# A change to a kernel

A Trainium2 kernel in Tile. Each change is traced through the code before it is run; then its result is given, and at the end why.

## The inputs

From the reference program:

~~~python
D_MODEL = 1024
BATCH = 1
SEQ = 128
DEPTH = 2
DEC_BATCH = 1
DEC_SEQ = 512
PAST_LEN = 128
GRID_W = 64
HEAD_DIM = 64
SSM_WIDTH = D_MODEL // 4
SSM_GROUP_CH = 16
SSM_GROUPS = SSM_WIDTH // SSM_GROUP_CH
SSM_STATE = 64
NA_HEADS = (D_MODEL // 4) // HEAD_DIM
NA_WIDTH = NA_HEADS * HEAD_DIM
NA_WIN_R = 8
NA_WIN_C = 16
NA_QCB = 16
NA_KCB = NA_QCB + NA_WIN_C
NA_NCB = GRID_W // NA_QCB
GQA_HEADS = (D_MODEL // 2) // HEAD_DIM
GQA_KV_HEADS = 2
GQA_REP = GQA_HEADS // GQA_KV_HEADS
GQA_WIDTH = GQA_HEADS * HEAD_DIM
GQA_KV_WIDTH = GQA_KV_HEADS * HEAD_DIM
MIX_WIDTH = SSM_WIDTH + NA_WIDTH + GQA_WIDTH
IN_WIDTH = SSM_WIDTH + 3 * NA_WIDTH + GQA_WIDTH + 2 * GQA_KV_WIDTH
D_FF = ((8 * D_MODEL + 3 * 256 - 1) // (3 * 256)) * 256
ROPE_THETA = 10000.0
Q_BLOCK = 128
LN_EPS = 1e-6
RMS_EPS = 1e-6
DEEPNORM_ALPHA = (2 * DEPTH) ** 0.25
DEEPNORM_BETA = (8 * DEPTH) ** -0.25
kernel_name = 'hybrid_s5_natten_gqa_diffusion_step'
~~~

The reference program's inputs, by name, type and shape:

~~~text
x_prompt: float32 [1, 128, 1024]
x_sample: float32 [1, 512, 1024]
c: float32 [1, 1024]
cache_na_k: float32 [1, 2, 128, 4, 64]
cache_na_v: float32 [1, 2, 128, 4, 64]
cache_gqa_k: float32 [1, 2, 128, 2, 64]
cache_gqa_v: float32 [1, 2, 128, 2, 64]
state_ssm_re: float32 [1, 2, 2, 16, 64]
state_ssm_im: float32 [1, 2, 2, 16, 64]
c_ctx: float32 [1024]
w_ada: float32 [2, 1024, 6144]
b_ada: float32 [2, 6144]
w_in: float32 [2, 1024, 1792]
w_out: float32 [2, 1024, 1024]
q_norm_g: float32 [2, 64]
k_norm_g: float32 [2, 64]
na_bias: float32 [2, 4, 15, 31]
ssm_lam_re: float32 [2, 2, 16, 64]
ssm_lam_im: float32 [2, 2, 16, 64]
ssm_log_dt: float32 [2, 2, 16]
ssm_b_re: float32 [2, 2, 16, 64, 16]
ssm_b_im: float32 [2, 2, 16, 64, 16]
ssm_c_re: float32 [2, 2, 16, 16, 64]
ssm_c_im: float32 [2, 2, 16, 16, 64]
ssm_d: float32 [2, 256]
w_ssm_glu: float32 [2, 256, 256]
ln1_g: float32 [2, 1024]
ln1_b: float32 [2, 1024]
ln2_g: float32 [2, 1024]
ln2_b: float32 [2, 1024]
w_ffn_in: float32 [2, 1024, 5632]
w_ffn_out: float32 [2, 2816, 1024]
~~~

## The kernel

This version passes the check below. Parts that the changes do not touch are left out, as marked.

~~~python
import math
import numpy as np
import concourse.bass as bass
import concourse.tile as tile
from concourse import mybir
F32 = mybir.dt.float32
F32R = mybir.dt.float32r
I32 = mybir.dt.int32
AF = mybir.ActivationFunctionType
ALU = mybir.AluOpType
AX = mybir.AxisListType
L = 2
D = 1024
NT = 5
KD = 8
# ... lines 16 to 26 left out
KCS = (0, 8, 24, 32)
NEG = -1.0e38
SLAB = 640
# ... lines 30 to 35 left out
_PROMPT, _SAMPLE = _perm()
def _shape_constants():
    ident = np.eye(128, dtype=np.float32)
# ... lines 39 to 58 left out
    return dict(ident=ident, rope=rope, eye16=eye16, namask=namask)
def _na_geometry():
    drs, dcs, vs = [], [], []
    for cb in (0, 1, 3):
        q = _SAMPLE[cb * 128:(cb + 1) * 128]
        k0 = KCS[cb] * 8
        k = _SAMPLE[k0:k0 + 256]
# ... lines 66 to 78 left out
def _prepare(inp):
    g = {k: np.asarray(v) for k, v in inp.items()}
    A = _shape_constants()
    xp = g["x_prompt"][0][_PROMPT]
    xs = g["x_sample"][0][_SAMPLE]
    A["x"] = np.concatenate([xp, xs], 0).reshape(NT, 128, D)
    cond = np.stack([g["c_ctx"], g["c"][0]], 0)
    A["cond"] = cond.reshape(2, KD, 128).transpose(2, 1, 0)
    A["w_ada"] = g["w_ada"]
# ... lines 88 to 93 left out
    A["w_in"] = w.reshape(L, 7, KD, 128, 256).transpose(0, 1, 3, 2, 4)
    A["w_out"] = g["w_out"].reshape(L, 2, 2, 2, 128, 2, 512).transpose(0, 1, 5, 2, 4, 3, 6)
    w = g["w_ffn_in"].reshape(L, KD, 128, 2, NFF, 128)
# ... lines 97 to 99 left out
        A[n] = g[n]
# ... lines 101 to 109 left out
    ldt = np.broadcast_to(g["ssm_log_dt"][..., None], (L, 2, 16, 64))
    par = [g["ssm_lam_re"], g["ssm_lam_im"], ldt, g["state_ssm_re"][0], g["state_ssm_im"][0]]
    par = [_state_layout(a) for a in par]
    bc = [g["ssm_b_re"], g["ssm_b_im"], g["ssm_c_re"].transpose(0, 1, 2, 4, 3), g["ssm_c_im"].transpose(0, 1, 2, 4, 3)]
    bc = [_state_layout(a).reshape(L, 128, 256) for a in bc]
    A["ssm_par"] = np.concatenate(par + bc, 2)
    A["ssm_d"] = g["ssm_d"].reshape(L, 16, 16).transpose(0, 2, 1)
    A["w_glu"] = g["w_ssm_glu"].reshape(L, 2, 128, 256).transpose(0, 2, 1, 3)
    return {k: np.ascontiguousarray(v) for k, v in A.items()}
_OUT_SHAPES = dict(y=(NT, 128, D), na_k=(L, 128, 256), na_v=(L, 128, 256), g_k=(L, 128, 128), g_v=(L, 128, 128),
                   st=(L, 128, 2, 16))
def _collect(r):
    ip, isv = np.argsort(_PROMPT), np.argsort(_SAMPLE)
    y = np.asarray(r["y"]).reshape(NTOK, D)
# ... lines 124 to 126 left out
    st = np.asarray(r["st"]).reshape(L, 2, 64, 2, 8, 2)
    st = st.transpose(3, 0, 5, 4, 1, 2).reshape(2, 1, L, 2, 16, 64)
    return (yp, ys, kv(r["na_k"], 4), kv(r["na_v"], 4), kv(r["g_k"], 2), kv(r["g_v"], 2), st[0], st[1])
class Build:
    NRAW = 3
    NW = 7
    SIZES = dict(b5=1280, xs=640, ys=768, k4=1024, ev=512, zt=512)
    BUFS = dict(b5=6, xs=8, ys=4, k4=10, ev=4, zt=2)
# ... lines 135 to 141 stand in the diff
    MODV = ((3,), (0, 2, 3), (1, 2, 3))
    def __init__(self, tc, I, O):
        self.tc, self.nc, self.I, self.O = tc, tc.nc, I, O
        self.n = 0
    def nm(self, s):
        self.n += 1
        return f"{s}_{self.n}"
    def big(self, tag, n=None, dt=F32):
# ... lines 150 to 152 left out
    def xs(self, dt=F32, n=SLAB):
        return self.big("xs", n, dt)
# ... lines 155 to 158 left out
    def ev(self, dt=F32, n=512):
        return self.big("ev", n, dt)
    def zt(self, n=512):
        return self.big("zt", n)
    def small(self, n, dt=F32, tag=None, bufs=None):
        return self.smallp.tile([128, n], dt, name=self.nm("sm"), tag=tag or f"sm{n}", bufs=bufs)
    def psT(self):
        return self.psp.tile([128, 512], F32, name=self.nm("psT"), tag="T", bufs=2)
    def psM(self):
        return self.psp.tile([128, 512], F32, name=self.nm("psM"), tag="M", bufs=2)
    def psS(self):
        return self.psp.tile([128, 2, 512], F32, name=self.nm("psS"), tag="S", bufs=2)
# ... lines 171 to 179 left out
    def inv_sqrt(self, o, v):
        self.nc.gpsimd.tensor_tensor(out=o, in0=v, in1=self.mhalf.broadcast_to([128, v.shape[1]]), op=ALU.pow)
    def stats(self, x):
        V = self.nc.vector
# ... lines 184 to 190 left out
        V.tensor_scalar(out=h, in0=v, scalar1=EPS, scalar2=None, op0=ALU.add)
        self.inv_sqrt(r, h)
        V.tensor_scalar(out=m, in0=m, scalar1=-1.0, scalar2=None, op0=ALU.mult)
        return m, r, t
    def stats_of(self, x, sums, junk, tag):
        V = self.nc.vector
        m, q, q1, t, r = self.columns(tag, 5, 4)
        if len(sums) == 2:
            V.tensor_scalar(out=m, in0=sums[0], scalar1=sums[1], scalar2=-1.0 / D, op0=ALU.add, op1=ALU.mult)
        else:
            V.tensor_scalar(out=m, in0=sums[0], scalar1=-1.0 / D, scalar2=None, op0=ALU.mult)
        n = D // len(junk)
        for i, o in enumerate(junk):
# ... lines 204 to 206 left out
        V.tensor_scalar(out=q, in0=q, scalar1=1.0 / D, scalar2=EPS, op0=ALU.mult, op1=ALU.add)
        self.inv_sqrt(r, q)
        return m, r, t
    def normalise(self, x, outs, stats=None, vec=()):
        m, r, b = stats or self.stats(x)
        self.nc.vector.tensor_tensor(out=b, in0=m, in1=r, op=ALU.mult)
        for i in range(2):
            xi = x[:, i * 512:(i + 1) * 512]
            if i in vec:
# ... lines 216 to 221 left out
    def split(self, src, hi, lo, lo_eng=None):
        nc = self.nc
        nc.scalar.copy(hi, src)
        (lo_eng or nc.vector).tensor_tensor(out=lo, in0=src, in1=hi.bitcast(F32), op=ALU.subtract)
    def evac(self, i, out, in_):
        if i % 2 == 0:
            self.nc.vector.tensor_copy(out, in_)
        else:
            self.nc.scalar.copy(out, in_)
    def wload(self, src, lo_eng=None):
        nc = self.nc
        raw = self.wp.tile([128, 1024], F32, name=self.nm("wr"), tag="wr", bufs=self.NRAW)
        n = math.prod(src.shape[1:])
        rv = raw[:, 0:n]
# ... lines 236 to 238 left out
        return [self.wsplit(raw[:, c:c + 512], lo_eng) for c in range(0, n, 512)]
    def wsplit(self, src, lo_eng=None):
        hi, lo = [self.wp.tile([128, 512], F32R, name=self.nm(t), tag=t, bufs=self.NW) for t in ("wh", "wl")]
# ... lines 242 to 245 left out
        nc.tensor.matmul(ps, lhsT=ah, rhs=bh, start=first, stop=False)
        nc.tensor.matmul(ps, lhsT=ah, rhs=bl, start=False, stop=False)
        nc.tensor.matmul(ps, lhsT=al, rhs=bh, start=False, stop=last)
    def setup(self):
        nc, I = self.nc, self.I
# ... lines 251 to 255 left out
        self.condT = load("condT", [128, KD, 2], I["cond"])
        self.silc = c.tile([128, KD, 32], F32, name="silc")
        nc.vector.memset(self.silc, 0.0)
        nc.scalar.activation(self.silc[:, :, 0:2], self.condT, AF.Silu)
        self.ident = load("ident", [128, 128], I["ident"])
# ... lines 261 to 263 left out
    def setup_more(self):
        nc, I = self.nc, self.I
# ... lines 266 to 271 left out
        raw = self.zt(384)
        nc.sync.dma_start(raw, I["namask"])
        nc.scalar.copy(self.mask, raw)
    def ada_begin(self, l):
        nc, I = self.nc, self.I
        bcol = self.smallp.tile([128, 48], F32, name=self.nm("bcol"), tag="bcol", bufs=2)
        nc.sync.dma_start(bcol, I["b_ada_c"][l])
# ... lines 279 to 309 stand in the diff
        got = pt.rearrange("p (j r) -> p j r", j=4)[:, :, 0:2]
        bc = bcol[:, vec * 8 + half * 4:vec * 8 + half * 4 + 4].unsqueeze(2).broadcast_to([128, 4, 2])
        if vec in (1, 4):
# ... lines 313 to 326 stand in the diff
        return t
    def mod_T(self, xn, i, modc, v0, vec, halves=(0, 1)):
        nc = self.nc
        cd = 0 if i == 0 else 1
        for half in halves:
            pt = self.psT()
            for j in range(4):
                nc.tensor.transpose(pt[:, j * 128:(j + 1) * 128], xn[half][:, j * 128:(j + 1) * 128], self.ident)
            for j in range(4):
                k = half * 4 + j
                o, p = xn[half][:, j * 128:(j + 1) * 128], pt[:, j * 128:(j + 1) * 128]
                sc, sh = modc[:, v0 + 1, k, cd:cd + 1], modc[:, v0, k, cd:cd + 1]
                if j in vec:
# ... lines 340 to 342 left out
            yield half, xn[half]
    def ssm_tables(self, l, nxt, eng, side):
        nc, I = self.nc, self.I
        V, S, G = nc.vector, nc.scalar, nc.gpsimd
# ... lines 347 to 376 left out
        c2 = float(np.float32(np.round((two_pi - c1) * 2.0 ** 20) / 2.0 ** 20))
# ... lines 378 to 382 left out
        V.scalar_tensor_tensor(out=y, in0=kf, scalar=-c1, in1=ai, op0=ALU.mult, op1=ALU.add)
        V.scalar_tensor_tensor(out=y, in0=kf, scalar=-c2, in1=y, op0=ALU.mult, op1=ALU.add)
        V.scalar_tensor_tensor(out=y, in0=kf, scalar=-c3, in1=y, op0=ALU.mult, op1=ALU.add)
        y = ts(y, 3.1415925, ALU.min, -3.1415925, ALU.max, o=y)
        ya = sm()
        V.scalar_tensor_tensor(out=ya, in0=y, scalar=-1.0, in1=y, op0=ALU.mult, op1=ALU.max)
# ... lines 389 to 391 left out
        self.function(AF.Silu if side else AF.Exp, cs[:, 0:1])
# ... lines 393 to 399 left out
        for base, n in ((1, 1), (2, 2), (4, 4)):
            a_r, a_i = pwr[:, 1:1 + n, :], pwi[:, 1:1 + n, :]
            b_r = pwr[:, base:base + 1, :].broadcast_to([128, n, 16])
            b_i = pwi[:, base:base + 1, :].broadcast_to([128, n, 16])
# ... lines 404 to 411 left out
        lam8 = self.smallp.tile([128, 2, 16], F32, name=self.nm("lam8"), tag="lam8", bufs=1)
# ... lines 413 to 425 left out
        T = nxt["T"] = dict(
# ... lines 427 to 430 left out
            lam8=lam8, r8=self.smallp.tile([128, 16], F32, name=self.nm("r8"), tag="r8", bufs=1), h0=self.smallp.tile([128, 32], F32, name=self.nm("h0"), tag="h0", bufs=1))
        V.tensor_copy(T["h0"], par[:, 48:80])
        V.tensor_copy(T["r8"], r8)
        yield
        ec, es = self.k4().rearrange("p (a e) -> p a e", a=16), self.k4().rearrange("p (a e) -> p a e", a=16)
        sr, si = cs, sn
        for _ in range(3):
# ... lines 438 to 446 left out
        for m in range(6):
            n = 1 << m
            br = sr.unsqueeze(2).broadcast_to([128, 16, n])
            bi = si.unsqueeze(2).broadcast_to([128, 16, n])
            q1 = self.ev().rearrange("p (a e) -> p a e", a=16)[:, :, 0:n]
# ... lines 452 to 458 left out
            if m < 5:
# ... lines 460 to 465 left out
                if side and m in (2, 3, 4):
                    yield
        for w, t in ((0, ec), (1, es)):
            for d in range(2):
                v = t.rearrange("p (a d) e -> p a d e", d=2)[:, :, d, :]
                o_s, o_p = (16, 0) if d == 0 else (0, 64)
                dst = T["R"][:, :, w, d, :].rearrange("a p e -> p a e")
                wq.dma_start(dst[:, :, o_s:o_s + 64], v)
                wq.dma_start(dst[:, :, o_p:o_p + 16], v[:, :, 0:16])
        yield
# ... lines 476 to 484 left out
        fr = cfr.unsqueeze(2).broadcast_to([128, 16, 16])
        fi = cfi.unsqueeze(2).broadcast_to([128, 16, 16])
# ... lines 487 to 494 left out
        for hf in range(2):
            ps_ = slice(64 * hf, 64 * hf + 64)
            S.copy(cb[ps_, :, :, 16 * hf:16 * hf + 16], cc[ps_])
        pws = []
        for lo in range(2):
            pw = nb[:, 512 + 256 * lo:768 + 256 * lo].rearrange("p (w a k) -> p w a k", w=2, a=16)
            for w, src in ((0, pwr), (1, pwi)):
                v = src.rearrange("p k (a d) -> p d a k", d=2)[:, :, :, lo:lo + 8]
                o = pw[:, w].rearrange("p (a d) k -> p d a k", d=2)
                S.copy(o[:, 0], v[:, 0])
                S.copy(o[:, 1], v[:, 1, :, ::-1])
            pws.append(pw)
        def tmp(n=512):
            return self.ev(n=n)
        def powtab(wv, pw, h, sign, e):
            a = slice(4 * h, 4 * h + 4)
            out = []
            both = None if side else self.k4()
            for w in range(2):
                o = self.ev() if side else both[:, w * 512:w * 512 + 512]
                o, q = [x.rearrange("p (a k c) -> p a k c", a=4, k=8) for x in (o, tmp())]
                for x, dst in ((0, o), (1, q)):
                    e.tensor_tensor(out=dst, in0=pw[:, x, a].unsqueeze(3).broadcast_to([128, 4, 8, 16]),
                                    in1=wv[:, w ^ x, a].unsqueeze(2).broadcast_to([128, 4, 8, 16]), op=ALU.mult)
# ... lines 519 to 521 left out
        for h in range(4):
# ... lines 523 to 526 left out
            for pr in range(2):
                for d in range(2):
                    c0 = (pr * 2 + d) * 32
# ... lines 530 to 566 left out
    def ssm(self, l, zu, T, out):
        nc, I = self.nc, self.I
        V, S, G = nc.vector, nc.scalar, nc.gpsimd
# ... lines 570 to 661 left out
        nxt = front(0)
        yield
        sx = None
        for pair in range(NPAIR):
            cur = nxt
            vt = turn(*cur)
            if pair + 1 < NPAIR:
                nxt = front(pair + 1)
# ... lines 670 to 678 left out
        V.tensor_tensor(out=st, in0=l8, in1=s_r.unsqueeze(1).broadcast_to([128, 2, 16]), op=ALU.mult)
        V.tensor_tensor(out=q, in0=l8[:, 1], in1=s_i, op=ALU.mult)
        V.tensor_tensor(out=st[:, 0], in0=st[:, 0], in1=q, op=ALU.subtract)
        V.tensor_tensor(out=q, in0=l8[:, 0], in1=s_i, op=ALU.mult)
        V.tensor_tensor(out=st[:, 1], in0=st[:, 1], in1=q, op=ALU.add)
        V.tensor_tensor(out=st, in0=st, in1=fs[:, 1].rearrange("p w a d -> p w (a d)"), op=ALU.add)
# ... lines 685 to 717 left out
        V = nc.vector
        m = self.small(4, tag="pm", bufs=2)
        s = sp.rearrange("p b (h k) -> p (b h) k", h=2)[:, 0:nh, 0:128]
        V.tensor_reduce(out=m[:, 0:nh], in_=s, axis=AX.X, op=ALU.max)
        V.tensor_tensor(out=P, in0=s, in1=m[:, 0:nh].unsqueeze(2).broadcast_to([128, nh, 128]), op=ALU.subtract)
# ... lines 723 to 726 left out
        V.tensor_reduce(out=sm[:, 0:nh], in_=P, axis=AX.X, op=ALU.add)
        V.reciprocal(sm[:, 0:nh], sm[:, 0:nh])
        V.tensor_tensor(out=P, in0=P, in1=sm[:, 0:nh].unsqueeze(2).broadcast_to([128, nh, 128]), op=ALU.mult)
# ... lines 730 to 737 left out
        nc, I = self.nc, self.I
        V, S, G = nc.vector, nc.scalar, nc.gpsimd
# ... lines 740 to 766 left out
        pt = self.psT()
# ... lines 768 to 770 left out
        V.tensor_tensor(out=kc[:, :, 1], in0=pv, in1=kc[:, :, 0].bitcast(F32), op=ALU.subtract)
# ... lines 772 to 778 left out
    def na_units(self, l, N, mh, ml):
        nc = self.nc
        V, S, G = nc.vector, nc.scalar, nc.gpsimd
# ... lines 782 to 800 left out
        def front(cb):
            k0 = 128 + KCS[cb] * 8
# ... lines 803 to 806 left out
            for hh in range(2):
# ... lines 808 to 812 left out
                for w in range(2):
                    c0 = (hh * 2 + w) * 128
# ... lines 815 to 853 left out
    def pipelined(self, units, depth, between=None):
        live = {}
        for n in range(len(units) + depth):
            with self.tc.high_priority(self.PRIO):
                if n < len(units):
                    live[n] = units[n][0](units[n][2])
                if n >= depth:
                    _, back, a = units[n - depth]
# ... lines 862 to 873 left out
    def gqa_kv(self, l, zkv):
        nc, I = self.nc, self.I
        V, G = nc.vector, nc.gpsimd
        tab = self.rope_table(l, 1, self.ys(n=640))
# ... lines 878 to 883 left out
        V.tensor_reduce(out=ss, in_=sq.rearrange("p (t d) -> p t d", d=64), axis=AX.X, op=ALU.add)
        V.tensor_scalar(out=ss, in0=ss, scalar1=1.0 / 64, scalar2=EPS, op0=ALU.mult, op1=ALU.add)
        rs = self.rsqrt(ss, 10, "k")
        V.tensor_tensor(out=kz3, in0=kz3, in1=rs.unsqueeze(2).broadcast_to([128, 10, 64]), op=ALU.mult)
# ... lines 888 to 894 left out
        V.tensor_tensor(out=kv4, in0=kv4, in1=tab[:, 0].unsqueeze(2).broadcast_to([128, 5, 2, 64]), op=ALU.mult)
# ... lines 896 to 900 left out
        for h in range(2):
# ... lines 902 to 906 left out
            H, Lo = kH[h], kL[h]
# ... lines 908 to 916 left out
        tab = self.rope_table(l, 0, self.k4()[:, 0:640] if self.QTAB else vt[:, 640:1280])
# ... lines 918 to 923 left out
        V = self.nc.vector
        V.tensor_scalar(out=ss, in0=ss, scalar1=1.0 / 64, scalar2=EPS, op0=ALU.mult, op1=ALU.add)
        sc = self.rsqrt(ss, 20, "q")
        V.tensor_scalar(out=sc, in0=sc, scalar1=SCALE, scalar2=None, op0=ALU.mult)
        return sc
    def gqa_q(self, i, zq, K):
        nc = self.nc
        V, S, G = nc.vector, nc.scalar, nc.gpsimd
# ... lines 932 to 934 left out
        tab = K["tab"]
        V.tensor_tensor(out=qr.rearrange("p (h d) -> p h d", d=64), in0=q.rearrange("p (h d) -> p h d", d=64),
                        in1=tab[:, 0, i].unsqueeze(1).broadcast_to([128, 4, 64]), op=ALU.mult)
# ... lines 938 to 943 left out
        pt = self.psT()
# ... lines 945 to 952 left out
    def gqa_units(self, l, kv, zq, K, ss, mixd):
        nc = self.nc
        V, S, G = nc.vector, nc.scalar, nc.gpsimd
# ... lines 956 to 965 left out
        def prompt_front(_):
            qT = prepare(0)
            sp = self.psS()
            for hh in range(4):
                for w in range(2):
                    c0 = (kv * 2 + w) * 128
                    nc.tensor.matmul(sp[:, hh // 2, (hh % 2) * 256:(hh % 2) * 256 + 192],
                                     lhsT=qT[:, hh * 128:(hh + 1) * 128], rhs=K["kp"][:, c0:c0 + 192], start=(w == 0),
# ... lines 974 to 980 left out
        def prompt_back(_, front):
# ... lines 982 to 984 left out
            S.copy(PT, pt)
            op = self.psT()
            for hh in range(4):
                o = hh % 2
                nc.tensor.matmul(op[o * 64:o * 64 + 64, (hh // 2) * 128:(hh // 2) * 128 + 128],
                                 lhsT=v0, rhs=PT[:, hh * 128:(hh + 1) * 128],
                                 start=True, stop=True, tile_position=(0, o * 64))
            outs[0] = self.small(256, tag="go", bufs=2)
            S.copy(outs[0], op[:, 0:256])
            store(0)
        def front(a):
# ... lines 996 to 998 left out
            for hh in range(2):
                h = pr * 2 + hh
                sch = sc[0][:, i * 4 + h:i * 4 + h + 1]
                sp = self.psS()
# ... lines 1003 to 1015 left out
        def back(a, front):
# ... lines 1017 to 1020 left out
            for b, js in enumerate(((0, 1), (2, 3), (4,))):
# ... lines 1022 to 1025 left out
                S.copy(PT, pt[:, 0:n])
                PTs.append(PT)
            for j in range(5):
                for hh in range(2):
                    c0 = (j % 2) * 256 + hh * 128
                    nc.tensor.matmul(pt[hh * 64:hh * 64 + 64, 256:384], lhsT=K["v"][:, j, kv * 64:kv * 64 + 64],
                                     rhs=PTs[j // 2][:, c0:c0 + 128], start=(j == 0), stop=(j == 4),
                                     tile_position=(0, hh * 64))
# ... lines 1034 to 1037 left out
            S.copy(o, pt[:, 256:384])
# ... lines 1039 to 1045 left out
    def win_w(self, l, piece):
        w = [b for j in range(2) for b in self.wload(self.I["w_in"][l, piece][:, 4 * j:4 * j + 4, :], self.nc.gpsimd)]
        return [tuple(w[k // 2][x][:, (k % 2) * 256:(k % 2) * 256 + 256] for x in range(2)) for k in range(KD)]
    def win_w_side(self, l, piece, his, los):
# ... lines 1050 to 1052 left out
        for j in range(2):
            raw = self.wp.tile([128, 1024], F32, name=self.nm("wr"), tag="wr", bufs=self.NRAW)
            nc.sync.dma_start(raw.rearrange("p (k c) -> p k c", k=4), self.I["w_in"][l, piece][:, 4 * j:4 * j + 4, :])
            for k in range(4 * j, 4 * j + 4):
                self.split(raw[:, (k % 4) * 256:(k % 4) * 256 + 256], his[k], los[k], nc.gpsimd)
                out.append((his[k], los[k]))
        return out
    def win_tile(self, w, i, hh, hl, put):
        ps = self.psM()[:, 0:256]
        a = slice(i * 128, (i + 1) * 128)
        for k in range(KD):
            self.mm3(ps, hh[:, k, a], hl[:, k, a], w[k][0], w[k][1], k == 0, k == KD - 1)
        t = self.small(256, tag="go", bufs=2)
        self.nc.scalar.copy(t, ps)
        put(i, t, ps)
    def win_T(self, w, m, b, hh, hl, put):
        ps = self.psM()[:, 0:320]
        a = slice(b * 320, (b + 1) * 320)
        for k in range(KD):
            c = slice(m * 128, (m + 1) * 128)
            self.mm3(ps, w[k][0][:, c], w[k][1][:, c], hh[:, k, a], hl[:, k, a], k == 0, k == KD - 1)
        put(m, b, ps)
    def put_u(self, zu):
        V, S = self.nc.vector, self.nc.scalar
        us = {}
        def put(m, b, ps):
# ... lines 1079 to 1082 left out
            if b == 0:
                a = ps[:, 0:128].rearrange("p (q t r) -> p t q r", q=2, t=8)
                S.copy(uv[:, :, 0:16].rearrange("p t (q r) -> p t q r", q=2), a)
                S.copy(sv[:, :, :, 0:3], ps[:, 128:320].rearrange("p (q t r) -> p t r q", q=3, t=8))
# ... lines 1087 to 1090 left out
    def put_qk(self, l, hp, zqk):
        nc = self.nc
        def put(m, b, ps):
            t = self.zt(320)
            nc.scalar.copy(t, ps)
            nc.sync.dma_start(zqk[m][:, b * 320:(b + 1) * 320], t)
            if m == 1 and b == 0:
                pt = self.psM()
                nc.tensor.transpose(pt[:, 0:128], t[:, 0:128], self.ident)
                ko = self.zt(128)
                nc.scalar.copy(ko, pt[:, 0:128])
# ... lines 1102 to 1104 left out
        V, S, G = self.nc.vector, self.nc.scalar, self.nc.gpsimd
# ... lines 1106 to 1123 left out
        V.scalar_tensor_tensor(out=x, in0=x, scalar=r, in1=lb, op0=ALU.mult, op1=ALU.add, accum_out=s)
# ... lines 1125 to 1127 left out
    def newh(self):
        return [self.hp.tile([128, KD, NTOK], F32R, name=self.nm(t), tag=t) for t in ("hh", "hl")]
    def begin(self, l, M, side):
        nc = self.nc
        V, S = nc.vector, nc.scalar
        A = dict(M=M, h=self.newh(), zkv=self.dp.tile([NT, 128, 256], F32, name=self.nm("zkv")))
        A["zq"] = [self.dp.tile([NT, 128, 256], F32, name=self.nm("zq")) for _ in range(2)]
        A["sss"] = [self.small(20, tag="qss%d" % a, bufs=1) for a in range(2)]
        if side:
            w4 = self.win_w_side(l, 4, [self.ev(F32R) for _ in range(4)], [self.ys(F32R, 768) for _ in range(3)])
            w5 = self.win_w_side(l, 5, *[[self.b5(F32R) for _ in range(2)] for _ in range(2)])
        else:
            w4 = self.win_w_side(l, 4, *[[self.b5(F32R) for _ in range(2)] for _ in range(2)])
# ... lines 1141 to 1150 left out
        def tile_in(i, xn, halves=(0, 1)):
            hh, hl = A["h"]
            a = slice(i * 128, (i + 1) * 128)
            for half, x in self.mod_T(self.halves(xn), i, M["modc"], 0, self.MODV[l], halves):
                k = slice(4 * half, 4 * half + 4)
                self.split(x.rearrange("p (k c) -> p k c", k=4), hh[:, k, a], hl[:, k, a],
                           nc.vector if self.TIN[l][half] else nc.gpsimd)
        def piece4(i):
            self.win_tile(w4, i, *A["h"], put)
        def pieces5(tiles=range(NT)):
            w = w5 or self.win_w(l, 5)
            for i in tiles:
                yield self.win_tile(w, i, *A["h"], put_q(0))
        def tile_pieces(i):
            piece4(i)
            for _ in pieces5((i,)):
# ... lines 1167 to 1173 stand in the diff
        hh, hl = A["h"]
        zq, sss, put_q = A["zq"], A["sss"], A["put_q"]
        znv = self.dp.tile([NT, 128, 256], F32, name=self.nm("znv"))
        zu = self.dp.tile([256, NTOK], F32, name=self.nm("zu"))
        zqk = [self.dp.tile([2, 128, NTOK], F32, name=self.nm("zqk")) for _ in range(2)]
        mixd = self.dp.tile([4, 128, NTOK], F32, name=self.nm("mixd"))
        def put_v(i, t, ps):
            nc.sync.dma_start(znv[i], t)
            if i == 0:
                nc.sync.dma_start(self.O["na_v"][l], t)
        def tiles(piece, put, order=range(NT)):
            w = self.win_w(l, piece)
            for i in order:
                yield self.win_tile(w, i, hh, hl, put)
        def features(piece, put):
            w = self.win_w(l, piece)
            for m in range(2):
                for b in range(2):
                    yield self.win_T(w, m, b, hh, hl, put)
        def chain(*gens):
            for g in gens:
                yield from g
        K = self.gqa_kv(l, zkv)
        for _ in features(0, self.put_u(zu)):
            pass
        mx = []
        def mixed(k):
            if not mx:
# ... lines 1202 to 1207 stand in the diff
            next(fill, None)
        for _ in range(self.TAB1):
            next(tab, None)
        units, preps = [], []
        for kv in range(2):
            u, prep = self.gqa_units(l, kv, zq[kv], K, sss[kv], mixd)
            units += u
            preps += [(prep, a[2][0]) for a in u]
        def between(n):
            for _ in range(self.TABN[n]):
                next(tab, None)
            for _ in range(self.SSMN[n]):
# ... lines 1220 to 1228 stand in the diff
        self.pipelined(units, 1, between)
        for _ in fill:
            pass
        Ns = [self.na_prep(l, 0, zqk[0], znv)]
        def gqa_out(k):
            t = self.k4()[:, 0:SLAB]
            nc.sync.dma_start(t, mixd[k])
            self.split(t, *mixed(4 + k), V if self.MIXE[k] else G)
        units = self.na_units(l, Ns[0], *mixed(2))
        live, n, depth = {}, 0, self.DEPTH
        for n in range(10 + depth):
# ... lines 1240 to 1248 left out
            if n >= depth:
                with self.tc.high_priority(self.PRIO):
                    units[n - depth][1](units[n - depth][2], live.pop(n - depth))
                for _ in range(self.SSMC[n - depth]):
                    next(ssm, None)
        for _ in ssm:
            pass
        return self.wout(l, M, mx, xsrc, nxt)
# ... lines 1257 to 1263 left out
    XR = 4
    QTAB = 1
    MIXE = (0, 0, 0, 1)
    MIX = (6, 6, 8, 8)
    SSMC = (1, 2, 0, 2, 1, 0, 1, 0, 2, 1)
    def wout(self, l, M, mx, xsrc, nxt):
        nc, I = self.nc, self.I
        V, G = nc.vector, nc.gpsimd
# ... lines 1272 to 1278 stand in the diff
                rows[key] = self.bcast_row(src)
            return rows[key]
        junk = None
        for group in self.GROUPS:
            for i in group:
                xs[i] = self.k4()
                nc.sync.dma_start(xs[i], xsrc[i])
                sums[i] = self.columns("wsum")
            for n in range(2):
                cs = slice(n * 512, (n + 1) * 512)
                s2 = self.psS()
                ps = [s2[:, 0], s2[:, 1]] + ([self.psM()] if len(group) == 3 else [])
                for j, pair in enumerate((2, 3, 0, 1)):
                    w = self.wload(I["w_out"][l, pair // 2, n, pair % 2], self.LO[j % 2] and G)
                    for p, i in zip(ps, group):
                        a = slice(i * 128, (i + 1) * 128)
                        for kk in range(2):
                            k = 2 * pair + kk
                            self.mm3(p, mh[:, k, a], ml[:, k, a], *w[kk], j + kk == 0, j + kk == 4)
                for p, i in zip(ps, group):
# ... lines 1299 to 1308 stand in the diff
                junk = junk or (self.k4(),)
                s = self.post_ln(xs[i], row("lg", I["ln1_g"][l]), row("lb", I["ln1_b"][l]), sums[i], junk,
# ... lines 1311 to 1320 stand in the diff
    LNF = (('vector', 'vector', 'vector', 'vector', 'vector'), ('gpsimd', 'gpsimd', 'gpsimd', 'gpsimd', 'vector'))
    SIDE0 = 2
    LB = ((0, 0), (0, 0), (0, 0), (0, 0), (0, 0))
    TIN = ((0, 1), (1, 1))
    FILL0 = (2, 1)
    POW = (0, 0, 0, 1, 0, 0, 0, 1)
    def cols(self, i):
        c = (256, 128, 0, 384, 512)[i]
        return lambda t: t[..., c:c + 128]
    def ffn_in_tile(self, xn, i, modc, H):
        V, G = self.nc.vector, self.nc.gpsimd
        hh, hl = H["h"]
        for _ in self.mod_T(xn, i, modc, 3, self.MODV[2]):
            pass
# ... lines 1335 to 1337 left out
        if i < 3:
            c0, n = ((0, 64), (64, 128), (192, 128))[i]
            H["B", i] = first = [x[:, :, 0:n][:, :, ::-1] for x in t]
            for k, x in enumerate(first):
                self.split(x, hh[:, 4 * k:4 * k + 4, c0:c0 + n], hl[:, 4 * k:4 * k + 4, c0:c0 + n], G)
        if i in (1, 2):
            return
        if i == 0:
            c0, n = 0, 64
            second = [x[:, :, 64:128] for x in t]
        else:
            c0, n = 64 + 128 * (i - 3), 128
            first, second = H["B", i - 2], t
        (b11, b21), (b12, b22) = first, second
        a, b = slice(c0, c0 + n), slice(320 + c0, 320 + c0 + n)
        for x in ("T3", "T2", "T4"):
            if x not in H:
                H[x] = [self.b5(F32R).rearrange("p (k c) -> p k c", k=4) for _ in range(2)]
# ... lines 1356 to 1360 left out
        self.split(b12, *[x[:, :, a] for x in H["T3"]])
        tt(b21, b21, b22)
        self.split(b22, *[x[:, :, a] for x in H["T2"]])
        self.split(b21, *[x[:, :, a] for x in H["T4"]])
    def ffn_in_weights(self, l, f):
        nc = self.nc
        V, S, G = nc.vector, nc.scalar, nc.gpsimd
        A = []
        for j in range(2):
            raw = self.wp.tile([128, 1024], F32, name=self.nm("wr"), tag="wr", bufs=self.NRAW)
            nc.sync.dma_start(raw, self.I["w_ffn_in"][l, f][:, 4 * j:4 * j + 4].rearrange("p k a c -> p (k a c)"))
            rv = raw.rearrange("p (k a c) -> p a k c", k=4, a=2)
# ... lines 1373 to 1376 left out
        def block(x, eng=G):
            hi, lo = [self.wp.tile([128, 512], F32R, name=self.nm(t), tag=t, bufs=self.NW)
# ... lines 1379 to 1382 left out
        S1 = self.wp.tile([128, 512], F32, name=self.nm("ws"), tag="ws", bufs=1).rearrange("p (k c) -> p k c", k=4)
# ... lines 1384 to 1390 left out
    def psA(self):
        self.turn += 1
        return self.psM() if self.turn % 2 else self.psT()
    turn = 0
    def ffn_in(self, l, f, H):
        nc = self.nc
        V, S = nc.vector, nc.scalar
        A11, A12, S1, S2, S3, S4, A22 = self.ffn_in_weights(l, f)
        hh, hl = H["h"]
        def block(k0, c0):
            return [t[:, k0:k0 + 4, c0:c0 + 320] for t in (hh, hl)]
# ... lines 1402 to 1406 left out
        gh, gl = self.xs(F32R), self.xs(F32R)
# ... lines 1408 to 1415 left out
        S.copy(ta, p1)
        add(u, ta, product(S2, H["T2"]))
# ... lines 1418 to 1420 left out
        p7 = product(S3, H["T3"])
# ... lines 1422 to 1425 left out
        self.after = tb[:, 0:1]
        add(u, u, product(A22, H["T4"]))
        V.tensor_tensor(out=v, in0=v, in1=tb, op=ALU.mult)
# ... lines 1429 to 1432 left out
    def ffn_in_plain(self, l, f, H):
        nc = self.nc
        V, S, G = nc.vector, nc.scalar, nc.gpsimd
        hh, hl = H["h"]
        A = {}
        for j in range(2):
            raw = self.wp.tile([128, 1024], F32, name=self.nm("wr"), tag="wr", bufs=self.NRAW)
            nc.sync.dma_start(raw, self.I["w_ffn_in"][l, f][:, 4 * j:4 * j + 4].rearrange("p k a c -> p (k a c)"))
            rv = raw.rearrange("p (k a c) -> p a k c", k=4, a=2)
            for a in range(2):
                if (f, j, a) == (1, 1, 1):
                    hi, lo = self.wp.tile([128, 512], F32R, name=self.nm("ws"), tag="ws", bufs=1), self.ev(F32R)
                else:
                    hi, lo = [self.wp.tile([128, 512], F32R, name=self.nm(t), tag=t, bufs=self.NW) for t in ("wh", "wl")]
# ... lines 1447 to 1449 left out
        def product(ps, A, k0, c0, first, last):
            for k in range(4):
                self.mm3(ps, A[0][:, k], A[1][:, k], hh[:, k0 + k, c0:c0 + 320], hl[:, k0 + k, c0:c0 + 320],
# ... lines 1453 to 1455 left out
        gh, gl = self.xs(F32R), self.xs(F32R)
        g = self.ys()
        u, v = g[:, 0:320], g[:, 320:640]
        two = self.psS()
        for a in range(2):
            ps = two[:, a, 0:320]
            product(ps, A[a, 0], 0, 0, True, True)
            S.copy(q[a], ps)
# ... lines 1464 to 1468 left out
        V.tensor_tensor(out=u, in0=u, in1=v, op=ALU.mult)
        self.split(u[:, ::-1], gh[:, 0:320], gl[:, 0:320])
        yield
# ... lines 1472 to 1482 left out
        yield gh, gl
    def ffn(self, l, xs, M, H, nxt, ada):
        nc, I = self.nc, self.I
        V, S = nc.vector, nc.scalar
        side = self.ffn_side(l, nxt, ada)
        rows = {}
        def row(key, src):
# ... lines 1490 to 1494 left out
        for key, cd in (("gp", 0), ("gs", 1)):
            row(key, M["gates"][1, cd])
        for part, nf in enumerate(PARTS):
            gT = []
            plain = [self.ffn_in_plain(l, f, H) for f in range(f0, min(f0 + nf, self.EARLY))]
            for p in plain:
                next(p)
            for f in range(f0, f0 + nf):
                gT.append(next(plain[f]) if f < self.EARLY else self.ffn_in(l, f, H))
                if f >= self.SIDE0:
                    with self.tc.issue_after(self.mark.ins):
                        next(side, None)
            last = part == len(PARTS) - 1
            def weights(n):
                cs = slice(n * 512, (n + 1) * 512)
                return [b for k0 in range(0, nf, 2) for b in self.wload(wo[:, f0 + k0:f0 + min(k0 + 2, nf), cs])]
            def product(n, i, w, ps=None, sums=None):
# ... lines 1512 to 1516 left out
                g = row("gp", M["gates"][1, 0]) if i == 0 else row("gs", M["gates"][1, 1])
                t = ps
                V.tensor_tensor(out=t, in0=ps, in1=g[:, cs], op=ALU.mult)
                if part == 0:
                    V.scalar_tensor_tensor(out=xs[i][:, cs], in0=xs[i][:, cs], scalar=ALPHA, in1=t, op0=ALU.mult,
                                           op1=ALU.add)
                elif last:
                    self.residual(xs[i][:, cs], t, sums[n])
                else:
                    V.tensor_tensor(out=xs[i][:, cs], in0=xs[i][:, cs], in1=t, op=ALU.add)
            if last:
# ... lines 1528 to 1531 left out
                for _ in side:
                    pass
                if l + 1 < L:
                    A = nxt["A"] = self.begin(l + 1, nxt["M"], True)
                for m, i in enumerate(self.ORD):
                    if l + 1 < L:
                        two = self.psS()
                        two = two[:, 0], two[:, 1]
                    else:
                        two = [self.psA() if b else self.psS()[:, 0] for b in self.LB[m]]
# ... lines 1542 to 1546 left out
                    s = self.post_ln(xs[i], row("lg", I["ln2_g"][l]), row("lb", I["ln2_b"][l]), sums, junk,
                                     self.LNF[l][m], parts)
                    if not parts:
                        nc.sync.dma_start(out, xs[i])
                    if l + 1 < L:
                        self.normalise(xs[i], self.halves(xs[i]), self.stats_of(xs[i], s, junk, "lsn"),
                                       self.NORMV[1])
                        for j in self.ORD[max(m - 1, 0):m] + self.ORD[m:] * (m == NT - 1):
                            A["tile_in"](j, xs[j])
                            A["tile_pieces"](j)
            else:
                for n in range(2):
                    w = weights(n)
# ... lines 1560 to 1574 stand in the diff
        while True:
            a, b = next(ada, 0), next(tab, 0)
            if a == 0 and b == 0:
                return
            yield
    TAB0 = (1, 0, 0, 0, 1, 1, 2)
    def run(self):
        tc, I = self.tc, self.I
        from contextlib import ExitStack
        with ExitStack() as es:
# ... lines 1585 to 1587 left out
            self.smallp = pool("small", bufs=2)
            self.wp = pool("w", bufs=1)
# ... lines 1590 to 1594 left out
            xmid = self.dp.tile([NT, 128, D], F32, name="xmid")
            self.xout = [xmid, self.O["y"]]
            self.setup()
            nxt = {}
            M = self.ada_begin(0)
            tab = self.ssm_tables(0, nxt, self.nc.vector, False)
            n = 0
            ring = [self.xs] * self.XR + [self.ys] * self.YR + [lambda t=t: self.wp.tile([128, 512], F32, name=self.nm("wa"), tag=t, bufs=self.NW)
                                          for t in ("wh", "wl") for _ in range(self.NW)]
            xs = []
            def more(k):
                for _ in range(k):
                    next(tab, None)
            for half in range(2):
                for vec in range(2):
                    self.ada(0, M, vec, half, [ring[(n + j) % len(ring)] for j in range(KD)])
                    n += KD
                    if n == KD:
                        self.setup_more()
                    if n == self.XPOS * KD:
                        for i in range(NT):
                            xs.append(self.k4())
                            self.nc.sync.dma_start(xs[i], I["x"][i])
                            self.normalise(xs[i], self.halves(xs[i]), None, self.NORMV[0])
                        more(self.TAB0[0])
                if half == 0:
                    A = self.begin(0, M, False)
                for i in range(NT if half == 0 else 0):
                    A["tile_in"](i, xs[i], (0,))
            more(self.TAB0[1])
            for i in range(NT):
                A["tile_in"](i, xs[i], (1,))
                A["piece4"](i)
# ... lines 1628 to 1637 stand in the diff
    Build(tc, I, O).run()
def kernel(**inputs):
    import concourse.bacc as _bacc
    from concourse.bass_utils import run_bass_kernel_spmd as _run
    nc = _bacc.Bacc("TRN2", target_bir_lowering=False, num_devices=1)
    prepared = _prepare(inputs)
    arrays, I, O = {}, {}, {}
    for name, a in prepared.items():
        arrays[f"in_{name}_dram"] = a
        I[name] = nc.dram_tensor(f"in_{name}_dram", a.shape, mybir.dt.from_np(a.dtype), kind="ExternalInput").ap()
    for name, shape in _OUT_SHAPES.items():
# ... lines 1649 to 1653 left out
~~~

## The check

Each version is built for the chip and then run in the instruction-level simulator with its race detector on. The run must end, and the outputs must be finite and agree with the reference within bounds. A version can fail by a data race, a semaphore race, a deadlock, NaN or inf, wrong values, a read of memory that it has not written, or a refusal by the build. The simulator fills memory that was never written with NaN and refuses most reads of bytes that still belong to an earlier tile. Tile gives a tile its slot at its first write; tiles of one tag take their slots in the order in which the code first writes them, while other ready work may be reordered; a deadlock over slots is found when the kernel is built. The race detector takes semaphore waits and drains, with what follows from them, as order. Queue order serves between TensorE's matmuls and transposes, except in the row-tile case below; on another engine it does not order a compute instruction's write after an earlier compute instruction's read, whatever the distance. It also counts as data races, when nothing orders them, two engines on one PSUM bank and 32-partition quadrant, reads included; two matmuls from different row tiles of one tiling mode into one bank and quadrant; and two Pool instructions in which different Q7 cores both read or both write the same 16 partitions, the cores being counted from each operand's start partition. A wait on an engine's compute instruction covers its earlier compute instructions. Most reads of SBUF or PSUM bytes last written under another tensor's name are refused, padding included.

## Change 1, to the kernel above

~~~diff
--- before.py
+++ after.py
@@ -135,7 +135,7 @@
     TILES = (2, 1, 4, 3, 0)
     SSMN = (0, 0, 0, 0, 0, 0, 0, 1, 1, 1, 1, 1, 1, 1, 1, 1, 2, 0)
     WINN = (2, 0, 1, 1, 2, 0, 1, 1, 1, 1, 1, 1, 1, 1, 1, 1, 0, 2)
-    ADAN = (0,) * 6 + (1,) * 6 + (0,) * 6
+    ADAN = (0,) * 7 + (1, 2, 1, 2, 1, 2, 1, 2, 1, 1, 0)
     FILA = (2, 3, 2, 2, 2)
     DEPTH = 2
     LAG = 2
@@ -279,31 +279,20 @@
         return dict(
             modc=self.smallp.tile([128, 6, KD, 2], F32, name=self.nm("modc"), tag="modc", bufs=2), bcol=bcol,
             gates=self.dp.tile([2, 2, D], F32, name=self.nm("gates")))
-    ada_wide = True
-    def ada(self, l, M, vec, half, wide=None, side=False):
+    def ada(self, l, M, vec, half, wide=None):
         nc, I = self.nc, self.I
-        modc, bcol, gates = M["modc"], M["bcol"], M["gates"]
+        modc, bcol = M["modc"], M["bcol"]
         wv = I["w_ada"][l].rearrange("(k p) n -> p k n", p=128)
         c0 = vec * D + half * 512
-        bank = self.psS()[:, 0] if side and self.ada_wide else self.psM()
+        bank = self.psM() if wide else self.psS()[:, 0]
         ps, pt = bank[:, 0:128], bank[:, 128:256]
-        step = 1 if side or wide else 2
-        for k0 in range(0, KD, step):
-            if side:
-                raw = self.ev().rearrange("p (k n) -> p k n", k=1)
-            else:
-                if wide:
-                    raw = wide[k0]()[:, 0:512].rearrange("p (k n) -> p k n", k=1)
-                else:
-                    raw = self.wp.tile([128, step, 512], F32, name=self.nm("wa"), tag="wr", bufs=self.NRAW)
-            nc.sync.dma_start(raw, wv[:, k0:k0 + step, c0:c0 + 512])
-            for kk in range(step):
-                k = k0 + kk
-                for j in range(4):
-                    nc.tensor.matmul(ps[32 * j:32 * j + 32, :], lhsT=self.silc[:, k, :],
-                                     rhs=raw[:, kk, j * 128:(j + 1) * 128], start=(k == 0), stop=(k == KD - 1),
-                                     tile_position=(0, 32 * j))
-        mrow = self.ev(n=128) if side else self.zt(128)
+        for k in range(KD):
+            raw = wide[k]()[:, 0:512] if wide else self.ev()
+            nc.sync.dma_start(raw, wv[:, k, c0:c0 + 512])
+            for j in range(4):
+                nc.tensor.matmul(ps[32 * j:32 * j + 32, :], lhsT=self.silc[:, k, :], rhs=raw[:, j * 128:(j + 1) * 128],
+                                 start=(k == 0), stop=(k == KD - 1), tile_position=(0, 32 * j))
+        mrow = self.zt(128) if wide else self.ev(n=128)
         nc.scalar.copy(mrow, ps)
         nc.tensor.transpose(pt, mrow, self.ident)
         mc = modc[:, vec, half * 4:half * 4 + 4, :]
@@ -313,14 +302,53 @@
             nc.vector.scalar_tensor_tensor(out=mc, in0=got, scalar=1.0, in1=bc, op0=ALU.add, op1=ALU.add)
         else:
             nc.vector.tensor_tensor(out=mc, in0=got, in1=bc, op=ALU.add)
-        if vec in (2, 5) and half == 1:
-            gc = self.smallp.tile([128, 2, KD], F32, name=self.nm("gc"), tag="gc", bufs=1)
-            nc.vector.tensor_copy(gc, modc[:, vec].rearrange("p k c -> p c k"))
-            pt = bank[0:16, 256:384]
-            nc.tensor.transpose(pt, gc.rearrange("p c k -> p (c k)"), self.ident)
-            row = (self.ev(n=128) if side else self.zt(128))[0:16]
-            nc.vector.tensor_copy(row, pt)
-            nc.sync.dma_start(gates[vec // 3].rearrange("c (k p) -> (c k) p", p=128), row)
+    def ada_stream(self, items):
+        nc, V = self.nc, self.nc.vector
+        made = loaded = None
+        items = list(items)
+        while items or loaded or made:
+            if made or loaded:
+                bank = self.psM()
+            if made:
+                (l, M, vec, q), mrow = made
+                pt = bank[:, 128:256]
+                nc.tensor.transpose(pt, mrow, self.ident)
+                got = pt.rearrange("p (x j r) -> p x j r", x=2, j=2)[:, :, :, 0:2]
+                mc = M["modc"][:, vec, 2 * q:2 * q + 2, :]
+                bc = M["bcol"][:, vec * 8 + 2 * q:vec * 8 + 2 * q + 2].unsqueeze(2).broadcast_to([128, 2, 2])
+                V.scalar_tensor_tensor(out=mc, in0=got[:, 0], scalar=float(vec in (1, 4)), in1=bc, op0=ALU.add,
+                                       op1=ALU.add)
+                V.tensor_tensor(out=mc, in0=got[:, 1], in1=mc, op=ALU.add)
+                if vec in (2, 5) and q == 3:
+                    gc = self.smallp.tile([128, 2, KD], F32, name=self.nm("gc"), tag="gc", bufs=1)
+                    V.tensor_copy(gc, M["modc"][:, vec].rearrange("p k c -> p c k"))
+                    pt = bank[0:16, 256:384]
+                    nc.tensor.transpose(pt, gc.rearrange("p c k -> p (c k)"), self.ident)
+                    row = self.zt(128)[0:16]
+                    V.tensor_copy(row, pt)
+                    nc.sync.dma_start(M["gates"][vec // 3].rearrange("c (k p) -> (c k) p", p=128), row)
+                made = None
+            if loaded:
+                item, raws = loaded
+                ps = bank[:, 0:128]
+                for k in range(KD):
+                    for j in range(2):
+                        g = 32 * (2 * (k % 2) + j)
+                        nc.tensor.matmul(ps[g:g + 32, :], lhsT=self.silc[:, k, :],
+                                         rhs=raws[k // 2][:, k % 2, j * 128:(j + 1) * 128], start=(k < 2),
+                                         stop=(k >= KD - 2), tile_position=(0, g))
+                mrow = self.zt(128)
+                nc.scalar.copy(mrow, ps)
+                made, loaded = (item, mrow), None
+            if items:
+                item = l, M, vec, q = items.pop(0)
+                wv = self.I["w_ada"][l].rearrange("(k p) n -> p k n", p=128)
+                c0 = vec * D + q * 256
+                raws = [self.ev().rearrange("p (k n) -> p k n", k=2) for _ in range(4)]
+                for m, raw in enumerate(raws):
+                    nc.sync.dma_start(raw, wv[:, 2 * m:2 * m + 2, c0:c0 + 256])
+                loaded = item, raws
+            yield
     def bcast_row(self, src):
         t = self.k4()
         self.nc.sync.dma_start(t, src.partition_broadcast(128))
@@ -1167,7 +1195,7 @@
                 pass
         A["tile_in"], A["tile_pieces"], A["put_q"], A["piece4"], A["pieces5"] = tile_in, tile_pieces, put_q, piece4, pieces5
         return A
-    def layer(self, l, A, xsrc, T, nxt, tab, todo):
+    def layer(self, l, A, xsrc, T, nxt, tab):
         nc, I = self.nc, self.I
         V, S, G = nc.vector, nc.scalar, nc.gpsimd
         M, zkv = A["M"], A["zkv"]
@@ -1202,6 +1230,7 @@
                 mx.extend(self.newh())
             return mx[0][:, k], mx[1][:, k]
         ssm = self.ssm(l, zu, T, mixed)
+        ada = self.ada_stream((l, M, vec, q) for vec in (2, 3, 4) for q in range(4))
         fill = chain(tiles(6, put_q(1)), tiles(3, put_v), features(1, self.put_qk(l, 0, zqk[0])),
                      features(2, self.put_qk(l, 1, zqk[1])))
         for _ in range(self.FILL0[l]):
@@ -1220,9 +1249,8 @@
                 next(ssm, None)
             for _ in range(self.WINN[n]):
                 next(fill, None)
-            for _ in range(self.ADAN[n]):
-                if todo:
-                    self.ada(l, M, *todo.pop(0))
+            for _ in range(self.ADAN[n] if l == 0 else 0):
+                next(ada, None)
             if n + self.AHEAD < len(units):
                 with self.tc.high_priority(self.PRIO):
                     preps[n + self.AHEAD][0](preps[n + self.AHEAD][1])
@@ -1272,7 +1300,8 @@
         mh, ml = mx
         H = dict(h=mx)
         xs, rows, sums = {}, {}, {}
-        ada = self.ada_side(l, M, nxt)
+        ada = self.ada_stream((l, M, 5, q) for q in range(4))
+        next(ada)
         self.function(AF.Silu, self.after)
         def row(key, src):
             if key not in rows:
@@ -1299,10 +1328,7 @@
                     cd = 0 if i == 0 else 1
                     V.tensor_tensor(out=p, in0=p, in1=row(("g", cd), M["gates"][0, cd])[:, cs], op=ALU.mult)
                     self.residual(xs[i][:, cs], p, sums[i][n], ALPHA)
-            self.ada_wide = False
-            for _ in range(self.ADAW[min(self.GROUPS.index(group), 1)]):
-                next(ada, None)
-            self.ada_wide = True
+                next(ada)
             for i in group:
                 get = self.xs if i < 3 else self.ys
                 xn = get(n=512), get(n=512)
@@ -1311,10 +1337,11 @@
                                  self.LNW[i])
                 self.normalise(xs[i], xn, self.stats_of(xs[i], s, junk, "lsn"), self.NORMV[2])
                 self.ffn_in_tile(xn, i, M["modc"], H)
-        return self.ffn(l, xs, M, H, nxt, ada)
+        for _ in ada:
+            pass
+        return self.ffn(l, xs, M, H, nxt, self.ada_side(l, nxt))
     LO = (True, True)
     GROUPS = ((2, 1, 0), (3, 4))
-    ADAW = (0, 3)
     EARLY = 2
     ORD = (4, 3, 0, 1, 2)
     LNW = ("vector",) * 5
@@ -1560,15 +1587,12 @@
                     for i in self.ORD:
                         product(n, i, w)
             f0 += nf
-    def ada_side(self, l, M, nxt):
-        for half in range(2):
-            self.ada(l, M, 5, half, side=True)
-            yield
+    def ada_side(self, l, nxt):
         if l + 1 < L:
             nxt["M"] = self.ada_begin(l + 1)
             for vec in range(5):
                 for half in range(2):
-                    self.ada(l + 1, nxt["M"], vec, half, side=True)
+                    self.ada(l + 1, nxt["M"], vec, half)
                     yield
     def ffn_side(self, l, nxt, ada):
         tab = self.ssm_tables(l + 1, nxt, self.nc.vector, True) if l + 1 < L else iter(())
@@ -1628,10 +1652,9 @@
             for i, _ in enumerate(A["pieces5"]()):
                 more(self.TAB0[2 + i])
             xsrc = I["x"]
-            todo = [(2 + n // 2, n % 2) for n in range(6)]
             for l in range(L):
                 T, nxt = nxt["T"], {}
-                self.layer(l, A, xsrc, T, nxt, tab if l == 0 else iter(()), todo)
+                self.layer(l, A, xsrc, T, nxt, tab if l == 0 else iter(()))
                 xsrc = xmid
                 A = nxt.get("A")
 def build(tc, I, O):
~~~

### Trace

1. The hunks in order.
   - `ADAN`: new 18-entry tuple, counting steps of the stream made in `layer`.
   - `ada`: drops `side`, `ada_wide` and the two-k "wr" loads. The bank is `psM` if `wide`, else `psS()[:, 0]`; raws are the `wide` tiles or "ev"; `mrow` is "zt" or "ev". The block under `if vec in (2, 5) and half == 1` that fills `gates` is removed.
   - `ada_stream`: new generator using the "M" bank, four "ev" raws per item, "zt" `mrow` and row, "gc", `modc` and `gates`.
   - `layer`: drops `todo`, makes a stream over vec 2, 3, 4 and q 0..3, and steps it only `if l == 0`.
   - `wout`: stream over vec 5, with `next(ada)` at the start and after each `n`, and a drain before `ffn`. `ADAW` is removed.
   - `ada_side`: drops vec 5 of the current layer and keeps vec 0..4 of the next.
   - `run`: drops `todo`.

2. Length and count of `ADAN`. 7 zeros plus 11 entries is 18, as before. The sum is 1+2+1+2+1+2+1+2+1+1 = 14. The stream has 12 items: step 1 loads item 0, step 2 multiplies item 0 and loads item 1, step 12 multiplies item 10 and loads item 11, step 13 multiplies item 11, step 14 transposes and adds item 11. All 14 steps are taken by n = 16, so layer 0's vec 2, 3, 4 are complete before `wout`.

3. Count in `wout`. 4 items need 6 steps. One `next(ada)` at the start and two groups times two `n` give 5, so no StopIteration. `for _ in ada: pass` runs step 6, which makes the last columns and writes `gates[1]`. `ffn` is called afterwards, so its `row("gp", M["gates"][1, 0])` follows in program order on the same tile.

4. Shapes of the stream. For k = 0, g is 0 and 32; for k = 1, 64 and 96; k = 6 returns to 0 and 32, and k = 7 to 64 and 96. `start=(k < 2)` opens each column group once and `stop=(k >= KD - 2)` marks its last matmul. Raw m holds k = 2m and 2m+1, and `raws[k // 2][:, k % 2, ...]` matches. Each raw is 2 × 256 = 512 columns, the "ev" size. After the transpose, column 64x + 32j + r is parity x, block j, row r, which is `"p (x j r)"` with r = 32. The two Vector instructions add both parities, the bias and 1.0 for vec 1 and 4. Each has one PSUM input, as the Trainium skill's PSUM page requires. The target `2 * q + j` agrees with c0 = vec·1024 + 256q.

5. Do the transposes and the accumulation share a bank harmfully? In one step the transposes into columns 128:256 and 256:384 are issued before the first matmul into 0:128, so no bit clear falls between matmuls of an open group. Each 32-partition quadrant holds one group, and the PSUM page states that groups in different quadrants of one bank are independent. The column tiles all use row tile 0 and all 128 rows, so no two row tiles meet. The Vector reads and Tensor writes are of one tile, so Tile orders them. This closes.

6. Can the "ev" slots deadlock? Four raws fill all four "ev" slots and are released only by the matmuls of the next step. An "ev" request made by other code between two steps must wait for those matmuls. The matmuls need the raws, `silc` and an "M" bank. The "M" users printed in between are `win_tile`, `win_T` and `put_qk`, which take "small", "zt" and weight tiles, not "ev". Any "ev" use inside `ssm` and the GQA units would be in left-out lines, as most "M" uses of `ssm` are. No cycle follows from the printed lines, though the margin is thin.

7. In `wout`, step 1 of the stream loads "ev" raws before `psS` is taken. Weight loads there use "wr", "wh" and "wl". Step 2 comes after `n` = 0 of the first group and takes "M" after the group's `psM` tile has been read by `residual`. No printed cycle arises.

8. `ada` after the change. For `half` in `run`, `wide` is given, so "zt" and `psM` are used as before. From `ada_side`, `wide` is None: "ev" raws one at a time, `psS()[:, 0]`, and `mrow` from "ev". The slot of each raw is freed by its own four matmuls. Matmul and transpose operands keep their shapes. This closes for `modc`.

9. Who writes `gates` now? `ada_begin` only creates the DRAM tile `[2, 2, D]` for each layer. The sole remaining write is in `ada_stream`: `nc.sync.dma_start(M["gates"][vec // 3]...` under `if vec in (2, 5) and q == 3`. In layer 0, vec 2 passes through the stream in `layer`, so `gates[0]` is written at its step 5; vec 5 passes in `wout`, so `gates[1]` is written. Both hold for layer 0.

10. For layer 1, is `gates[0]` written? Its M comes from `nxt["M"] = self.ada_begin(l + 1)`, and its vec 0..4 are made by `self.ada(l + 1, nxt["M"], vec, half)`. Vec 2 therefore goes through `ada`, whose printed body now ends after `mc` is written; the old tail that transposed `gc` and stored `gates[vec // 3]` is deleted. In `layer` with l = 1 the loop is `range(self.ADAN[n] if l == 0 else 0)`, so the new stream never takes one step. A generator that is never advanced issues nothing. In `wout` the layer-1 stream has only vec 5, and `vec // 3` is 1. So no instruction writes layer 1's `gates[0]`.

11. Is it read? `wout` runs for both layers and executes `V.tensor_tensor(out=p, in0=p, in1=row(("g", cd), M["gates"][0, cd])[:, cs], ...)`. For each new key `row` calls `bcast_row`, a DMA from that DRAM tile. In layer 1 the first such read comes after `n` = 0 of group (2, 1, 0). At that point the layer-1 stream has taken one step and written nothing, so the tile has had no write at all. `gates[1]` is written only at step 6, and would not cover the half `gates[0]` anyway. Could layer 0's values serve? Its `gates` is a separate tile under another name.

12. Weighing. The stream arithmetic, its counts and its bank use close; the "ev" occupancy remains a possible risk that rests on unseen lines. The missing store for layer 1 is met on every schedule: layer 1's first gating row in `wout` loads DRAM that nothing in this kernel has written under that name. If the load were let through, NaN would spread into the residual, but the read itself comes first. The forecast is a failure by a read of unwritten memory.

Verdict before the run: it reads memory that it has not written, or goes out of bounds (chance of passing: 4 in 100).

### Result

The version produced NaN or inf.

~~~text
NonfiniteError: gates_1080_5778 has 131072 nan elements, 100%
~~~

## Trying a fix

Step 10 found it, with step 11's read: `gates_1080_5778` is layer 1's `gates`, and 131072 is 128 × 1024, one row that `bcast_row` loads. The repair must store `gates[0]` where `ada` completes vec 2; `gates[1]` already has its store in `wout`'s stream.

~~~diff
--- before.py
+++ after.py
@@ -303,4 +303,12 @@
         else:
             nc.vector.tensor_tensor(out=mc, in0=got, in1=bc, op=ALU.add)
+        if vec == 2 and half == 1:
+            gc = self.smallp.tile([128, 2, KD], F32, name=self.nm("gc"), tag="gc", bufs=1)
+            nc.vector.tensor_copy(gc, modc[:, vec].rearrange("p k c -> p c k"))
+            pt = bank[0:16, 256:384]
+            nc.tensor.transpose(pt, gc.rearrange("p c k -> p (c k)"), self.ident)
+            row = self.ev(n=128)[0:16]
+            nc.vector.tensor_copy(row, pt)
+            nc.sync.dma_start(M["gates"][0].rearrange("c (k p) -> (c k) p", p=128), row)
     def ada_stream(self, items):
         nc, V = self.nc, self.nc.vector
~~~

The store follows the second half of vec 2, so all eight k columns of `modc` are ready and both condition rows of `gates[0]` are written before layer 1 starts. The block is the one the passing kernel ran there, with the same "ev" row and "gc" slot, and the bank is free of open groups. The added "ev" and "gc" tiles could upset slots beside the new stream, and later faults of layer 1 have been hidden so far, but neither seems likely. Chance of passing: 86 in 100.

The patched version passed the check.

The run confirms that layer 1's `gates[0]` was the only fault the check met: with the store back in `ada` it passes, though the patched version was not run on a chip. The patch cures the fault. It gives up only a little of the tidying of `ada`, since the gate block now stands in both `ada` and `ada_stream`; the four-raw stream and its schedule stay. The word "must" in the repair is too strong: by the code, layer 1's vec 2 could instead be taken through an `ada_stream` that is advanced before layer 1's `wout`, which would also store `gates[0]` (not run).

## Why change 1 failed

The deciding rule is the check's: memory never written holds NaN, and a load of it is caught. It applies to each layer's own DRAM tile, because `ada_begin` makes a new `gates` for each.

Before the change, the tail of `ada` under `if vec in (2, 5) and half == 1` protected these lines. Every path that made vec 2 or vec 5 went through `ada`, so the store came along whichever caller ran.

A chip would be harmed too: by the code, layer 1's `wout` product would be gated by whatever that DRAM holds (not run).

The trace in hindsight. The forecast was right in cause. Steps 10 and 11 decided it. Step 12 put a refused read first; the run stopped at that load but reported it as NaN.

Two statements are false. Step 9: "`gates[0]` is written at its step 5". Item i is transposed at step i + 3, so vec 2, q = 3 (item 3) comes at step 6, as step 2 of the trace counts for item 11 at step 14. Step 11: "comes after `n` = 0"; the read lies inside the pass n = 0, before its `next(ada)`.

Step 6's doubt over "ev" slots rested on left-out lines; the patched version keeps the same four raws and passes, so it does not deadlock.

To carry over. When a store moves from a shared helper into a generator, list every caller of the helper, per layer, and check that each output that is read later is still stored, either on that caller's own path or by a generator that is advanced before the read.
